# A change to a kernel

A Trainium2 kernel in Tile. Each change is traced through the code before it is run; then its result is given, and at the end why.

## The inputs

From the reference program:

~~~python
D_MODEL = 1024
BATCH = 1
SEQ = 1024
DEPTH = 1
PLE_DIM = 256
NORM_EPS = 1e-6
S5_WIDTH = 512
S5_GROUP = 16
S5_GROUPS = S5_WIDTH // S5_GROUP
S5_STATE = 64
S5_DT_MIN = 1e-3
S5_DT_MAX = 1e-1
LRU_WIDTH = 1280
LRU_HEADS = 10
LRU_HEAD_DIM = LRU_WIDTH // LRU_HEADS
LRU_C = 8.0
CONV_WIDTH = 4
IN_SPLITS = (
    S5_WIDTH,
    2 * S5_WIDTH,
    2 * S5_WIDTH + LRU_WIDTH,
    2 * S5_WIDTH + 2 * LRU_WIDTH,
    2 * S5_WIDTH + 2 * LRU_WIDTH + D_MODEL,
)
IN_COLS = 2 * S5_WIDTH + 2 * LRU_WIDTH + 2 * D_MODEL
kernel_name = 'hybrid_s5_rglru_gated_parallel'
~~~

The reference program's inputs, by name, type and shape:

~~~text
x: float32 [1, 1024, 1024]
p: float32 [1, 1, 1024, 256]
g_pre: float32 [1, 1024]
w_in: float32 [1, 1024, 5632]
s5_a_re: float32 [1, 32, 64]
s5_a_im: float32 [1, 32, 64]
s5_log_dt: float32 [1, 32]
s5_b_re: float32 [1, 32, 64, 16]
s5_b_im: float32 [1, 32, 64, 16]
s5_c_re: float32 [1, 32, 16, 64]
s5_c_im: float32 [1, 32, 16, 64]
s5_d: float32 [1, 512]
w_glu: float32 [1, 512, 1024]
w_bs: float32 [1, 512, 1024]
conv_w: float32 [1, 4, 1280]
conv_b: float32 [1, 1280]
lru_w_a: float32 [1, 10, 128, 128]
lru_b_a: float32 [1, 1280]
lru_w_x: float32 [1, 10, 128, 128]
lru_b_x: float32 [1, 1280]
lru_lambda: float32 [1, 1280]
w_bl: float32 [1, 1280, 1024]
w_out: float32 [1, 1024, 1024]
g_post: float32 [1, 1024]
w_ple: float32 [1, 256, 1024]
w_ple_gate: float32 [1, 1024, 1024]
~~~

## The kernel

This version passes the check below. Parts that the changes do not touch are left out, as marked.

~~~python
import math
from contextlib import ExitStack
import concourse.bass as bass
import concourse.tile as tile
from concourse import mybir
from concourse._compat import with_exitstack
from concourse.masks import make_identity
F32 = mybir.dt.float32
F32R = mybir.dt.float32r
I32 = mybir.dt.int32
AF = mybir.ActivationFunctionType
ALU = mybir.AluOpType
PSUM = bass.MemoryType.PSUM
DRAM = bass.MemoryType.DRAM
P = 128
NT = 1024
HT = 512
ND = 8
NS = 4
NL = 10
EPS = 1e-6
MAGIC = 12582912.0
# ... lines 23 to 25 left out
TWO_PI = (6.28125, 0.0019340515136718750, 1.2552365660667419e-06, -4.6957524e-10)
CPAR = (("g_pre", 8), ("g_post", 8), ("lam", 10), ("b_a", 10), ("b_x", 10), ("conv_b", 10), ("conv_w", 40))
SPAR = (("a_re", 48), ("a_im", 48), ("log_dt", 48), ("d_skip", 32), ("b", 1024), ("c", 1024))
PARTS = ("A11", "S2", "A12", "S3", "S1", "A22", "S4")
PARTS_EARLY_12 = ("A11", "S2", "A12", "S1", "S3", "S4", "A22")
def weight_plan():
    blocks, quads = [], []
    def chunk(names):
        first = len(blocks)
        blocks.extend(names)
        return (first, len(names))
    def cut(c):
        for o in range(0, c[1], 4):
            quads.append(("plain", c, o, min(4, c[1] - o)))
    def col(name, m, ks):
        return [(name, k, m) for k in ks]
    def plain(names):
        for o in range(0, len(names), 8):
            cut(chunk(names[o:o + 8]))
    def pairs(name, rows, nk, gates=None, parts=PARTS):
        h = nk // 2
        lo, hi = range(h), range(h, nk)
        c0 = chunk([b for ks in (lo, hi) for r in rows for b in col(name, r[0], ks)])
        c1 = chunk([b for ks in (lo, hi) for r in rows for b in col(name, r[1], ks)])
        for n, part in enumerate(parts):
            quads.append((part, c0, c1, 4))
            if n == 0 and gates is not None:
                plain([("w_a", gates, 0), ("w_x", gates, 0)])
    for m in range(0, ND, 2):
        plain(col("w_ple", m, range(2)) + col("w_ple", m + 1, range(2)))
    for m in range(0, NS, 2):
        for ks in (range(4), range(4, ND)):
            plain(col("w_in", m, ks) + col("w_in", m + 1, ks))
    for m in (36, 38, 40, 42, 28, 30, 32, 34, 4):
        pairs("w_in", [(m, m + 1)], ND)
    for m in range(NL):
        pairs("w_in", [(8 + m, 18 + m)], ND, m - 1 if m else None, PARTS_EARLY_12)
    pairs("w_in", [(6, 7)], ND, NL - 1)
    for d in range(ND):
        if d == 3:
            for js in ((0, 2), (1, 3)):
                pairs("w_glu", [(4 + j, j) for j in js], NS)
        if d == 0:
            for ks in (range(0, 4), range(4, 8), range(8, 10)):
                plain(col("w_bl", 0, ks) + col("w_bl", 1, ks))
        elif d > 1:
            for ks in (range(0, 8), range(8, 10)):
                plain(col("w_bl", d, ks))
    for d in range(0, ND, 4):
        pairs("w_bs", [(d, d + 1), (d + 2, d + 3)], NS)
    for ks in (range(4), range(4, 8)):
        for m in (0, 4):
            cut(chunk(col("w_out", m, ks) + col("w_out", m + 2, ks)))
    rows = [[chunk(col("w_out", m + i, range(ND))) for i in range(2)] for m in range(0, ND, 2)]
    for c0, c1 in rows:
        quads.extend((part, (c0[0], 4), c1, 4) for part in ("O2", "S3", "A22"))
    for c0, c1 in rows:
        quads.extend((part, c0, c1, 4) for part in ("O1", "O4"))
    cs = [chunk(col("w_ple_gate", m, range(ND))) for m in range(ND)]
    for _ in range(2):
        for c in cs:
            cut(c)
    return blocks, quads
BLOCKS, QUADS = weight_plan()
FIRST = {"A11": 6, "O2": 2, "O1": 1}
class Weights:
    RING = 6
    RAW = 4
    def __init__(self, ctx, tc, src):
        self.nc = tc.nc
        self.src = src
        self.rawp = ctx.enter_context(tc.tile_pool(name="wraw", bufs=self.RAW))
        self.tmp = ctx.enter_context(tc.tile_pool(name="wtmp", bufs=1))
        self.ring = ctx.enter_context(tc.tile_pool(name="wring", bufs=self.RING))
        self.raws = {}
        self.live = [[], []]
        self.loads = 0
        self.fetched = 0
        self.ready = []
        self.done = []
        self.sums = {}
        self.pos = 0
    def load(self, c):
        if c[1] == 2:
            t = self.tmp.tile([P, 2 * P], F32, tag="rawg", name=f"wraw{self.loads}")
        else:
            t = self.rawp.tile([P, 8 * P], F32, tag="raw", name=f"wraw{self.loads}")
        self.loads += 1
        self.nc.sync.dma_start(t[:, :c[1] * P], self.src[:, c[0] * P:(c[0] + c[1]) * P])
        return t
    def fetch(self, upto):
        while self.fetched <= min(upto, len(QUADS) - 1):
            q = QUADS[self.fetched]
            need = 2 if q[0] in FIRST else 1 if q[0] == "plain" and q[2] == 0 else 0
            small = need == 1 and q[1][1] == 2
            live = self.live[small] = [i for i in self.live[small] if i >= len(self.done)]
            if need + len(live) > (1 if small else self.RAW):
                return
            if need:
                last = self.fetched + (FIRST[q[0]] if need == 2 else 1 if q[1][1] > 4 else 0)
                last += q[0] == "A11" and self.fetched + 1 < len(QUADS) and QUADS[self.fetched + 1][0] == "plain"
                live += [last] * need
                self.raws[self.fetched] = [self.load(c) for c in q[1:1 + need]]
            elif q[0] == "plain":
                self.raws[self.fetched] = self.raws[self.fetched - 1]
            self.fetched += 1
    def sum(self, upto):
        G = self.nc.gpsimd
        while len(self.ready) <= min(upto, len(QUADS) - 1):
            i = len(self.ready)
            self.fetch(i)
            q = QUADS[i]
            s = self.sums
            def add(name, a, b, op, into=None):
                if into is None:
                    s[name] = self.tmp.tile([P, HT], F32, tag=name, name=f"w{name}_{i}")
                else:
                    s[name] = s[into]
                G.tensor_tensor(s[name], s[a], s[b], op)
            if q[0] == "plain":
                _, c, o, n = q
                self.ready.append((self.raws[i][0][:, o * P:(o + n) * P], n))
                continue
            if q[0] in FIRST:
                r0, r1 = self.raws[i]
                s.update(A11=r0[:, :HT], A12=r0[:, HT:], A21=r1[:, :HT], A22=r1[:, HT:])
            if q[0] in ("S2", "O2", "O1"):
                add("S1", "A21", "A22", ALU.add)
            if q[0] in ("S2", "O2", "O4"):
                add("S2", "S1", "A11", ALU.subtract)
            if q[0] in ("S4", "O4"):
                add("S4", "A12", "S2", ALU.subtract, "S2")
            if q[0] == "S3":
                add("S3", "A11", "A21", ALU.subtract, "A21")
            self.ready.append((s[q[0].replace("O", "S")], 4))
    def make(self, upto):
        nc = self.nc
        while len(self.done) <= min(upto, len(QUADS) - 1):
            i = len(self.done)
            self.sum(i)
            src, n = self.ready[i]
            t = self.ring.tile([P, 2, 4, P], F32R, tag="q", name=f"wq{i}")
            hi = t[:, 0].rearrange("p b m -> p (b m)")[:, :n * P]
            lo = t[:, 1].rearrange("p b m -> p (b m)")[:, :n * P]
            nc.scalar.activation(hi, src, AF.Copy)
            nc.gpsimd.tensor_tensor(lo, src, hi.bitcast(F32), ALU.subtract)
            self.done.append(t)
    def next(self):
        self.make(self.pos)
        t = self.done[self.pos]
        n = QUADS[self.pos][3]
        self.pos += 1
        return [(t[:, 0, b, :], t[:, 1, b, :]) for b in range(n)]
    def ahead(self, held=1):
        n = self.pos + self.RING - 1 - held
        self.make(n)
        self.fetch(n + 8)
        self.sum(n + 2)
# ... lines 184 to 193 left out
):
    nc = tc.nc
    V, S, G, T = nc.vector, nc.scalar, nc.gpsimd, nc.tensor
    const = ctx.enter_context(tc.tile_pool(name="const", bufs=1))
    dram = ctx.enter_context(tc.tile_pool(name="dram", bufs=1, space=DRAM))
    pp = ctx.enter_context(tc.tile_pool(name="pp", bufs=6, space=PSUM))
    px = ctx.enter_context(tc.tile_pool(name="px", bufs=2, space=PSUM))
    W = Weights(ctx, tc, w)
    pages = ctx.enter_context(tc.tile_pool(name="pages", bufs=1))
    page_pool = {i: pages for i in range(14)}
    def page(i, name, dt=F32R):
        return page_pool[i].tile([P, 2 * NT], dt, tag=f"pg{i}", name=name)
    ple_d = dram.tile([ND, P, NT], F32, name="ple_d")
    sgl_d = dram.tile([ND, P, NT], F32, name="sgl_d")
    sgs_d = dram.tile([ND, P, NT], F32, name="sgs_d")
    sil_d = dram.tile([NS, P, NT], F32, name="sil_d")
    ms_d = dram.tile([ND, P, NT], F32, name="ms_d")
    yl_d = dram.tile([NL, P, NT], F32, name="yl_d")
    u_d = dram.tile([NS, 8, 16, 8, P], F32, name="u_d")
    y_d = dram.tile([NS, 8, 16, 8, P], F32, name="y_d")
    def cst(shape, name, value=None, dt=F32):
        t = const.tile(shape, dt, name=name)
        if value is not None:
            V.memset(t, value)
        return t
# ... lines 219 to 232 left out
    HALF = [slice(0, HT), slice(HT, NT)]
    def split(hi, lo, src, eng=None):
        S.activation(hi, src, AF.Copy)
        (eng or V).tensor_tensor(lo, src, hi.bitcast(F32), ALU.subtract)
    def three(ps, wb, xb, start, stop, more=False):
        (wh, wl), (xh, xl) = wb, xb
        T.matmul(ps, wh, xh, start=start, stop=False, skip_group_check=more)
        T.matmul(ps, wh, xl, start=False, stop=False, skip_group_check=more)
        T.matmul(ps, wl, xh, start=False, stop=stop, skip_group_check=more)
    def bank(name):
        return pp.tile([P, HT], F32, tag="pp", name=name)
    bg = []
    def tick():
        for g in list(bg):
            if next(g, bg) is bg:
                bg.remove(g)
    def drain():
        while bg:
            tick()
    def plain(nk, rhs, name, halves=(0, 1), wblocks=None):
        ps = {h: bank(f"ps_{name}_{h}") for h in halves}
        k = 0
        while k < nk:
            if wblocks is None:
                W.ahead()
            for wb in (wblocks or W.next()):
                for h in halves:
                    three(ps[h], wb, rhs(k, h), k == 0, k == nk - 1)
                k += 1
            if wblocks is None:
                tick()
        return ps
    def two(nk, rhs, name, pre=lambda k: None):
        ps = [[bank(f"ps_{name}{t}_{h}") for h in range(2)] for t in range(2)]
        for k0 in range(0, nk, 4):
            wb = W.next()
            if k0 + 4 <= nk:
                wb += W.next()
            n = len(wb) // 2
            for k in range(k0, k0 + n):
                pre(k)
# ... lines 274 to 280 left out
    def strassen(ops, kh, npr, pool, name, dest, done, early_12=False, post=lambda: None):
        rng = range(npr)
        def run(op, banks, start):
            W.ahead()
            q = W.next()
            for i in rng:
                for k in range(kh):
                    three(banks[i], q[i * kh + k], ops[op](k), start and k == 0, k == kh - 1, not start)
            tick()
        def banks(n):
            return [bank(f"{name}{n}{i}") for i in rng]
        xs = banks("X")
        run("B11", xs, True)
        u2 = pool if isinstance(pool, list) else [
            pool.tile([P, HT], F32, tag=f"u2{i}", name=f"{name}u2{i}", bufs=1) for i in rng]
        for i in rng:
            S.activation(u2[i], xs[i], AF.Copy)
        post()
        ys = banks("Y")
        run("T2", ys, True)
        for i in rng:
            V.tensor_tensor(u2[i], u2[i], ys[i], ALU.add)
        post()
        run("B21", xs, False)
        for i in rng:
            done(i, "11", xs[i])
        post()
        mid = [("T3", banks("Z"), "21", "T4"), ("T1", banks("W"), "12", "B22")]
        if early_12:
            mid.reverse()
        c22 = [dest(i, "22") for i in rng]
        for n, (op, bs, _, _) in enumerate(mid):
            run(op, bs, True)
            for i in rng:
                V.tensor_tensor(c22[i], c22[i] if n else u2[i], bs[i], ALU.add)
                if n:
                    done(i, "22", c22[i])
            post()
        for n, (_, bs, which, op) in enumerate(mid):
            run(op, bs, False)
            for i in rng:
                c = dest(i, which)
                c = u2[i] if n and c is None else c
                V.tensor_tensor(c, u2[i], bs[i], ALU.add)
                done(i, which, c)
            post()
    def build_ops(q, ops, lo_eng):
        q11, q12, q21, q22 = q
        split(*ops["B11"], q11, lo_eng())
        split(*ops["B22"], q22, lo_eng())
        yield
        V.tensor_tensor(q11, q12, q11, ALU.subtract)
        V.tensor_tensor(q12, q22, q12, ALU.subtract)
        V.tensor_tensor(q22, q22, q11, ALU.subtract)
        split(*ops["T2"], q22, lo_eng())
        yield
        split(*ops["B21"], q21, lo_eng())
        V.tensor_tensor(q21, q21, q22, ALU.subtract)
        split(*ops["T3"], q12, lo_eng())
        yield
        split(*ops["T1"], q11, lo_eng())
        split(*ops["T4"], q21, lo_eng())
        yield
    def tok_rstd(v, ssq, n, name, res, diag):
        nch = n // P
        ps = px.tile([P, HT], F32, tag="px", name=f"pst_{name}")
        for c in range(nch):
            T.matmul(ps[:, c:c + 1], ssq[:, c * P:(c + 1) * P], ones[:, 0:1], start=True, stop=True)
        yield
        v = v.rearrange("p (i n) -> p i n", i=4)
# ... lines 351 to 359 left out
        for h in range(n // HT):
            pb = px.tile([P, HT], F32, tag="px", name=f"psb_{name}_{h}")
# ... lines 362 to 365 left out
            for c in range(4):
                cc = 4 * h + c
                T.matmul(pb[:, c * P:(c + 1) * P], ones, diag[:, cc, :], start=True, stop=True)
            res.append(pb)
        yield
    def pexp(take, src, n):
# ... lines 372 to 391 left out
        return e, m1
    def quarter(t):
        return t.rearrange("p (k n) -> p k n", n=HT)
    tc.swap_default_side()
    u2x = ExitStack()
    u2p = u2x.enter_context(tc.tile_pool(name="u2p", bufs=1))
    s5x = ExitStack()
    sk = s5x.enter_context(tc.tile_pool(name="sk", bufs=1))
    pctx = ExitStack()
    prob = pctx.enter_context(tc.tile_pool(name="prob", bufs=1))
    pro = pctx.enter_context(tc.tile_pool(name="pro", bufs=1))
    x_half = [pool.tile([P, 4, NT], F32, name=f"xt{i}") for i, pool in enumerate((pro, prob))]
    def xt(k, s=slice(0, NT)):
        return x_half[k // 4][:, k % 4, s]
    def two_rows(i, name, dt=F32):
        return page(i, name, dt).rearrange("p (k n) -> p k n", k=2)
    sdp = two_rows(9, "sdp")
    ssq = sdp[:, 0]
    pf, p_hi, p_lo = two_rows(12, "pf"), two_rows(3, "p_hi", F32R), two_rows(6, "p_lo", F32R)
    sqs = [two_rows(i, f"sqs{i}") for i in (0, 1)]
    ple_sb = [two_rows(i, f"ple_sb{i}") for i in (4, 5, 13, 2)]
    scratch = page(8, "scratch", F32)
    NPAR = sum(n for _, n in SPAR)
    NPT = NPAR - 2048
    pt = scratch[:, :NPT]
    braw = page(7, "braw", F32)
    ET = mybir.EngineType
    ctx.enter_context(tc.manual_schedule(engines={ET.PE, ET.DVE, ET.Activation, ET.Pool}))
    sgn = sk.tile([P, 1], F32, name="sgn")
    bb = sk.tile([P, 2, 512], F32, name="bb")
    d_skip = sk.tile([16, 32], F32, name="d_skip")
    r8 = sk.tile([P, 16], F32, name="r8")
    sinp = sk.tile([P, 160], F32, name="sinp")
    cosp = sk.tile([P, 160], F32, name="cosp")
    pw = sk.tile([P, 2, 9, 32], F32, name="pw")
    toep = sk.tile([P, 4, P], F32, name="toep")
    tq = sk.tile([P, 4, 32], F32, name="tq")
    G.memset(toep, 0.0)
    G.memset(sgn, 1.0)
    G.memset(sgn[64:], -1.0)
    def load_x(ks):
        for k in ks:
            nc.sync.dma_start(xt(k), x[k * P:(k + 1) * P, :])
# ... lines 435 to 454 left out
    def g32(t):
        return t.rearrange("p (g c) -> p g c", g=32)
# ... lines 457 to 461 left out
        def take(n):
            used[0] += n
            assert used[0] <= 2 * NT
            return scratch[:, used[0] - n:used[0]]
# ... lines 466 to 510 left out
        S.activation(sn, ph, AF.Sin, scale=0.5)
        S.activation(cs, ph, AF.Sin, scale=-0.5, bias=halfpi)
# ... lines 513 to 555 left out
        def wide(t, sign):
            if sign:
                s_ = take(32)
                G.tensor_tensor(s_, t, sgn.to_broadcast([P, 32]), ALU.mult)
                t = s_
            return t.unsqueeze(2).to_broadcast([P, 32, 16])
# ... lines 562 to 573 left out
    def prep_steps(n):
        for _ in range(n):
            next(prep, None)
    def prep_until(mark):
        while next(prep, mark) != mark:
            pass
    prep_steps(6)
    def square(k):
        sq = sqs[k % 2][:, k // 2 % 2] if k else ssq
        if k == 1:
            G.tensor_tensor(sq, xt(k), xt(k), ALU.mult)
        else:
            S.activation(sq, xt(k), AF.Square)
        if k:
            for h in range(2) if k == ND - 1 else (slice(None),):
                s = HALF[h] if k == ND - 1 else h
                V.tensor_tensor(ssq[:, s], ssq[:, s], sq[:, s], ALU.add)
    rb = []
    stats = tok_rstd(pro.tile([P, 4 * ND], F32, name="rs_pre"), ssq, NT, "pre", rb, sdp[:, 1])
# ... lines 593 to 599 left out
        ps = plain(2, lambda k, h: (p_hi[:, k, HALF[h]], p_lo[:, k, HALF[h]]), f"ple{m}",
                   wblocks=wb[2 * (m % 2):2 * (m % 2) + 2])
# ... lines 602 to 617 left out
    def hplain(k, h):
        hi, lo = hq[f"B{1 + k // 4}{1 + h}"]
        return hi[:, k % 4, :], lo[:, k % 4, :]
    def h_hi(k):
        for h in range(2):
            xs = xt(k, HALF[h])
            V.scalar_tensor_tensor(xs, xs, gpre[:, k:k + 1], rb[h], ALU.mult, ALU.mult)
            S.activation(hplain(k, h)[0], xs, AF.Copy)
    def h_build(k):
        if k == 0:
            h_hi(0)
        if k + 1 < ND:
            h_hi(k + 1)
        for h in range(2):
            hi, lo = hplain(k, h)
            (G if h and k in (1, 3) else V).tensor_tensor(lo, xt(k, HALF[h]), hi.bitcast(F32), ALU.subtract)
        if k == ND - 1:
            prep_until("den")
    def u_out(m, ps, tile):
        for h in range(2):
            up = tile(h).rearrange("p (j k) -> p j k", j=8)
            S.activation(up.rearrange("p j k -> p k j"), ps[h].rearrange("p (k j) -> p k j", j=8), AF.Copy)
            nc.sync.dma_start(
                u_d[m].rearrange("g c j k -> (g c) j k")[:, :, 64 * h:64 * h + 64], up)
    ups = quarter(page(9, "ups", F32))
    for t, ps in enumerate(two(ND, hplain, "u0", h_build)):
        u_out(t, ps, lambda h: ups[:, 2 * t + h, :])
    def t_sum(k):
        q11, q12, q21, q22 = (xt(4 * (a // 2) + k, HALF[a % 2]) for a in range(4))
        V.tensor_tensor(q11, q12, q11, ALU.subtract)
        V.tensor_tensor(q12, q22, q12, ALU.subtract)
        V.tensor_tensor(q22, q22, q11, ALU.subtract)
        V.tensor_tensor(q21, q21, q22, ALU.subtract)
    def t_split(n, i0, a):
        hops[n] = [quarter(page(i0 + j, f"h{n}{j}")) for j in range(2)]
        for k in range(4):
            split(hops[n][0][:, k, :], hops[n][1][:, k, :], xt(4 * (a // 2) + k, HALF[a % 2]))
# ... lines 655 to 676 left out
    u_out(2, u2, lambda h: pro.tile([P, HT], F32, tag=f"up{h}", name=f"up{h}"))
# ... lines 678 to 680 left out
    ev = s5x.enter_context(tc.tile_pool(name="ev", bufs=2))
    wk = s5x.enter_context(tc.tile_pool(name="wk", bufs=1))
    cc = wk.tile([P, 2, 512], F32, tag="cc", name="cc")
# ... lines 684 to 688 left out
    def s5_table(hb):
        i0 = 2 * hb
        tt = wk.tile([P, 2, 2, P], F32, tag="tt", name=f"tt{hb}", bufs=2)
        s5["tt", hb] = tt
        sb = wk.tile([P, 2, 2, 64], F32, tag="sb", name=f"sb{hb}")
# ... lines 694 to 707 left out
    def powers(t, hb, sl):
        return t[:, sl, 4 * hb:4 * hb + 4].rearrange("p d g -> p g d").unsqueeze(3)
    def s5_out_weights(hb):
        if hb == 0:
            G.tensor_tensor(cc[:, 0], cc[:, 0], sgn.to_broadcast([P, 512]), ALU.mult)
        ca = wk.tile([P, 4, 9, 16], F32, tag="ca", name=f"ca{hb}", bufs=2)
        s5["ca", hb] = ca
        t9 = wk.tile([P, 576], F32, tag="kt", name=f"t9_{hb}").rearrange("p (g d c) -> p g d c", g=4, d=9)
        pr, pi = (powers(t, hb, slice(0, 9)).to_broadcast([P, 4, 9, 16]) for t in (pw_r, pw_i))
        c1, c2 = (t[:, 4 * hb:4 * hb + 4, :].unsqueeze(2).to_broadcast([P, 4, 9, 16]) for t in (c_1, c_2))
        G.tensor_tensor(ca, pr, c1, ALU.mult)
        G.tensor_tensor(t9, pi, c2, ALU.mult)
        G.tensor_tensor(ca, ca, t9, ALU.subtract)
    def s5_main(hb, table, before):
        b, i0, g0 = hb // 2, 2 * hb, 4 * (hb % 2)
        ta = wk.tile([P, 2, 2, P], F32, tag="ta", name=f"ta{hb}")
        tb = wk.tile([P, 2, 2, P], F32, tag="tb", name=f"tb{hb}")
# ... lines 725 to 733 left out
        dec = wk.tile([P, 2, P], F32, tag="dec", name=f"dec{hb}")
        V.tensor_copy(dec, r8[:, i0:i0 + 2].unsqueeze(2).to_broadcast([P, 2, P]))
        V.memset(dec[:, :, 0:1], 0.0)
        dd = wk.tile([16, 4, 16], F32, tag="dd", name=f"dd{hb}")
# ... lines 738 to 742 left out
        U = wk.tile([P, 4, P], F32, tag="U", name=f"U{hb}")
        nc.sync.dma_start(U, u_d[b][g0:g0 + 4].rearrange("g c j k -> (c j) g k"))
        ps = px.tile([P, HT], F32, tag="px", name=f"pwin{hb}")
        for g in range(4):
            T.transpose(ps[:, g * P:(g + 1) * P], wt[:, g].rearrange("p c j -> p (c j)"), ident)
        win = wk.tile([P, 4, P], F32, tag="win", name=f"win{hb}")
        S.activation(win.rearrange("p g n -> p (g n)"), ps, AF.Copy)
        yield
        kt = wk.tile([P, 576], F32, tag="kt", name=f"kt{hb}")[:16, :HT].rearrange("p (g m) -> p g m", g=4)
        ps = px.tile([P, HT], F32, tag="px", name=f"pkt{hb}")
        for g in range(4):
            T.matmul(ps[:16, g * P:(g + 1) * P], bb_1[:, 4 * hb + g, :],
                     ca[:, g, 0:8, :].rearrange("p d c -> p (d c)"), start=True, stop=True)
        S.activation(kt.rearrange("p g m -> p (g m)"), ps[:16, :], AF.Copy)
        V.tensor_tensor(kt[:, :, 0:16], kt[:, :, 0:16], dd, ALU.add)
        for j in range(8):
            nc.sync.dma_start(toep[j::8, :, 16 * j:P], kt[:, :, 0:P - 16 * j])
        yield
        pin = px.tile([P, 2, 2, P], F32, tag="px", name=f"pin{hb}")
        for g in range(4):
            T.matmul(pin[:, g // 2, g % 2, :], win[:, g, :], U[:, g, :], start=True, stop=True)
        next(table, None)
        yield
        pq = wk.tile([P, 4, P], F32, tag="win", name=f"pq{hb}").rearrange("p (r i) n -> p r i n", r=2)
        for g2 in range(2):
            for r in range(2):
                S.activation(pq[64 * g2:64 * g2 + 64, r], pin[64 * r:64 * r + 64, :, g2, :], AF.Copy)
        q = wk.tile([P, 2, 2, P], F32, tag="q", name=f"q{hb}")
        cosb = tt[:, 0].unsqueeze(1).to_broadcast([P, 2, 2, P])
# ... lines 772 to 794 left out
        def finish():
            for _ in table:
                pass
            ysb = wk.tile([P, 4, P], F32, tag="ysb", name=f"ysb{hb}")
            ps = px.tile([P, HT], F32, tag="px", name=f"py{hb}")
            for g in range(4):
                o_ = ps[:, g * P:(g + 1) * P]
                T.matmul(o_, toep[:, g, :], U[:, g, :], start=True, stop=False)
                T.matmul(o_, ca[:, g, 1:9, :].rearrange("p d c -> p (d c)"), q[:, g // 2, g % 2, :],
                         start=False, stop=True)
            S.activation(ysb.rearrange("p g k -> p (g k)"), ps, AF.Gelu_apprx_tanh)
            nc.sync.dma_start(y_d[b][:, :, g0:g0 + 4].rearrange("j c g k -> (j c) g k"), ysb)
        return finish
    def s5_all():
        yield from s5_table(0)
        s5_out_weights(0)
        before = lambda: None
        for hb in range(8):
            before = yield from s5_main(hb, s5_table(hb + 1) if hb < 7 else iter(()), before)
        yield
        before()
    def ev_tile(name):
        return ev.tile([P, HT], F32, tag="c", name=name, bufs=4)
    def light(wm, m, dst, silu, pool, tmp):
        def dest(i, which):
            return tmp(f"c{which}_{wm}")
        def done(i, which, c):
            row, h = m + int(which[0]) - 1, int(which[1]) - 1
            t = c
            if which == "11" or silu:
                t = tmp(f"sg{which}_{wm}")
            S.activation(t, c, AF.Sigmoid)
            if silu:
                V.tensor_tensor(t, t, c, ALU.mult)
            nc.sync.dma_start(dst[row][:, HALF[h]], t)
        strassen(hop, 4, 1, u2p, f"L{wm}", dest, done)
    def u_last():
        u_out(3, u3, lambda h: ev_tile(f"up3{h}"))
        yield
    bg.append(u_last())
    bg.append(s5_all())
    for m in range(0, ND, 2):
        light(36 + m, m, sgl_d, False, ev, ev_tile)
    for m in range(0, ND, 2):
        light(28 + m, m, sgs_d, False, ev, ev_tile)
    light(4, 0, sil_d, True, ev, ev_tile)
    drain()
    s5x.close()
    lctx = ExitStack()
    l1 = lctx.enter_context(tc.tile_pool(name="l1", bufs=1))
    def lru_pair(m):
        xp = l1.tile([P, NT + 3], F32, tag="xp", name=f"xp{m}")
        c = l1.tile([P, NT], F32, tag="c", name=f"c{m}", bufs=2)
        g = l1.tile([P, NT], F32, tag="g", name=f"g{m}", bufs=2)
        w_ = [conv_w[:, 4 * m + j:4 * m + j + 1] for j in range(4)]
        def taps(h, js):
            cs = c[:, HALF[h]]
            for j in js:
                xs = xp[:, h * HT + j:h * HT + j + HT]
                if j == 3:
                    V.tensor_scalar(cs, xs, w_[3], conv_b[:, m:m + 1], ALU.mult, ALU.add)
                else:
                    V.scalar_tensor_tensor(cs, xs, w_[j], cs, ALU.mult, ALU.add)
        def dest(i, which):
            if which == "12":
                return xp[:, 3 + HT:]
            return g[:, HALF[int(which[1]) - 1]]
        def done(i, which, v):
            if which == "11":
                V.memset(xp[:, 0:3], 0.0)
                S.activation(xp[:, 3:3 + HT], v, AF.Copy)
                bg.append(lru_rest(m, taps, c, g))
            elif which == "12":
                taps(1, (3, 0, 1, 2))
        strassen(hop, 4, 1, u2p, f"R{m}", dest, done, True)
    def lru_rest(m, taps, c, g):
        taps(0, (3, 0))
# ... lines 872 to 874 left out
        chl = [l1.tile([P, 2, HT], F32R, tag=f"chl{h}", name=f"chl{m}{h}") for h in range(2)]
# ... lines 876 to 878 left out
        r = l1.tile([P, NT], F32, tag="r", name=f"r{m}")
        i = l1.tile([P, NT], F32, tag="i", name=f"i{m}")
        wb = W.next()
        def gates(h):
            for t, b, bias in ((r, wb[0], b_a), (i, wb[1], b_x)):
                ps = px.tile([P, HT], F32, tag="px", name=f"pg{m}{h}")
                three(ps, b, (chl[h][:, 0], chl[h][:, 1]), True, True)
                S.activation(t[:, HALF[h]], ps, AF.Sigmoid, bias=bias[:, m:m + 1])
        gates(0)
        split(chl[1][:, 0], chl[1][:, 1], c[:, HALF[1]])
        yield
        ta = l1.tile([P, NT], F32, tag="ta", name=f"lta{m}")
        sq = l1.tile([P, NT], F32, tag="sq", name=f"sq{m}")
# ... lines 892 to 894 left out
        S.activation(ta, r, AF.Tanh, scale=sp8[:, m:m + 1])
# ... lines 896 to 898 left out
        S.activation(r, r, AF.Exp, scale=nsp8[:, m:m + 1])
# ... lines 900 to 905 left out
        V.tensor_tensor_scan(sq, r, i, 0.0, ALU.mult, ALU.add)
        for _ in range(3 if m < NL - 1 else 1):
            yield
        V.tensor_tensor(g, sq, g, ALU.mult)
# ... lines 910 to 912 left out
    def op_pages(names, idx):
        t = {n: page(i, f"{names}{n}").rearrange("p (s k n) -> p s k n", s=2, k=2)
             for n, i in zip(("B11", "T2", "B21", "T3", "T1", "T4", "B22"), idx)}
        return t, {n: (lambda k, v=v: (v[:, 0, k, :], v[:, 1, k, :])) for n, v in t.items()}
    gops = {}
    gel = []
    def gel_load():
        for i in range(2):
            gel.append(page(i, f"gel{i}", F32).rearrange("p (k j c) -> p k j c", k=2, j=8))
        for b in range(NS):
            for g in range(8):
                nc.sync.dma_start(gel[b // 2][16 * g:16 * g + 16, b % 2], y_d[b][:, :, g].rearrange("j c k -> c j k"))
    yl = [None] * NL
    def yl_page(m):
        t = page(2 + m, f"yl{m}", F32).rearrange("p (s n) -> p s n", s=2)
        nc.sync.dma_start(t[:, 1], yl_d[m])
        yl[m] = t.bitcast(F32R)
        return t
    def yl_split(m, t):
        if m in (6, 8):
            S.activation(yl[m][:, 0], t[:, 1], AF.Copy)
        else:
            V.tensor_copy(yl[m][:, 0], t[:, 1])
        (G if m in (2,) else V).tensor_tensor(yl[m][:, 1], t[:, 1], t[:, 0], ALU.subtract)
    def yl_make():
        ts = []
        for pages_, splits in ((0, 0), (2, 0), (4, 0), (6, 1), (8, 2), (9, 3), (10, 4), (10, 7), (10, 8), (10, 10)):
            while len(ts) < pages_:
                ts.append(yl_page(len(ts)))
            if splits == 4:
                gel_load()
            while yl_done[0] < splits:
                yl_split(yl_done[0], ts[yl_done[0]])
                yl_done[0] += 1
            yield
    yl_done = [0]
    ylg = yl_make()
    bg.append(ylg)
    spare = []
    for tag, nb in (("xp", 1), ("c", 2)):
        t = l1.tile([P, NT + 3 if tag == "xp" else NT], F32, tag=tag, name=f"spare_{tag}", bufs=nb)
        spare += [t[:, HALF[0]], t[:, HALF[1]]]
    def spare_tile(name):
        spare.append(spare.pop(0))
        return spare[-1]
    light(6, 2, sil_d, True, l1, spare_tile)
    for gen in [g for g in bg if g is not ylg]:
        for _ in gen:
            pass
        bg.remove(gen)
    lctx.close()
    u2x.close()
    rp = ctx.enter_context(tc.tile_pool(name="rp", bufs=1))
    page_pool.update({i: rp for i in (14, 15, 16, 17, 18)})
    h2 = ctx.enter_context(tc.tile_pool(name="h2", bufs=1))
    def gel_build():
        while ylg in bg:
            yield
        gt, gop = op_pages("ge", range(12, 19))
        gops.update(gop)
        gq = [gel[a // 2][:, :, :, 64 * (a % 2):64 * (a % 2) + 64].rearrange("p k j c -> p k c j")
              for a in range(4)]
        yield from build_ops(
            gq, {n: [v[:, s].rearrange("p k (c j) -> p k c j", j=8) for s in range(2)] for n, v in gt.items()},
            lambda: V)
    def ylr(k, h):
        return yl[k][:, 0, HALF[h]], yl[k][:, 1, HALF[h]]
    def bl(ds):
        gs = {}
        for d in ds:
            for h in range(2):
                gs[d, h] = h2.tile([P, HT], F32, tag=f"g{d % 2}{h}", name=f"blg{d}{h}")
                nc.sync.dma_start(gs[d, h], sgl_d[d][:, HALF[h]])
        ps = two(NL, ylr, "bl") if len(ds) > 1 else [plain(NL, ylr, f"bl{ds[0]}")]
        for t, d in enumerate(ds):
            for h in range(2):
                V.tensor_tensor(gs[d, h], gs[d, h], ps[t][h], ALU.mult)
                nc.sync.dma_start(ms_d[d][:, HALF[h]], gs[d, h])
    bg.append(gel_build())
    bl((0, 1))
    bl((2,))
    drain()
    ysf = [page(i, f"ysf{i}", F32).rearrange("p (k n) -> p k n", k=2) for i in range(2)]
    for js, kk in (((0, 2), 0), ((1, 3), 1)):
        for i in range(2):
            nc.sync.dma_start(ysf[i][:, kk, :], sil_d[js[i]])
    et = quarter(page(11, "et", F32))
    ec = [h2.tile([P, HT], F32, tag=f"g0{i}", name=f"ec{i}") for i in range(2)]
    def glu(kk):
        def dest(i, which):
            return {"12": None, "22": ec[i], "21": et[:, 2 + i, :]}[which]
        def done(i, which, v):
            y = ysf[i][:, kk, HALF[int(which[1]) - 1]]
            if which[0] == "1":
                t = et[:, 2 + i, :]
                S.activation(t, v, AF.Sigmoid)
                V.tensor_tensor(y, y, t, ALU.mult)
            if which == "21":
                V.tensor_tensor(y, y, v, ALU.mult)
            elif which == "12":
                V.tensor_tensor(y, y, ec[i], ALU.mult)
        strassen(gops, 2, 2, [et[:, i, :] for i in range(2)], f"E{kk}", dest, done)
    glu(0)
    glu(1)
    yt, yop = op_pages("ys", range(12, 19))
    def ys_build():
        t = yl_page(NL - 1)
        yield
        yl_split(NL - 1, t)
        for kk in range(2):
            yield from build_ops([ysf[a // 2][:, kk, HALF[a % 2]] for a in range(4)],
                                 {n: [v[:, s, kk, :] for s in range(2)] for n, v in yt.items()}, lambda: V)
    bg.append(ys_build())
    for d in range(3, ND):
        bl((d,))
    drain()
    mpg = ((12, 13, 14, 15), (7, 8, 9, 10))
    def quads8(idx, name):
        t = [[quarter(page(idx[2 * s + q], f"{name}{s}{q}")) for q in range(2)] for s in range(2)]
        return lambda s, k: t[s][k // 4][:, k % 4, :]
    mg = {q: quarter(page(i, f"mg{q}", F32)) for q, i in ((11, 3), (21, 4), (12, 5), (22, 6))}
    mop = {}
    def op(name, i):
        mop[name] = [quarter(page(i + s, f"m{name}{s}")) for s in range(2)]
    def op_split(name, k, src, eng=None):
        split(mop[name][0][:, k, :], mop[name][1][:, k, :], src, eng)
    op("B11", 7)
    op("B21", 9)
    gsp = [quarter(page(i, f"gsp{i}", F32)) for i in (0, 11)]
    mlp = quarter(page(1, "mlp", F32))
    ftp = quarter(page(2, "ftp", F32))
    slot = [0, 0]
    todo, late, mls = [], [], []
    def prefetch():
        while len(mls) < min(len(todo), 3):
            _, _, row, h = todo[len(mls)]
            slot[1] += 1
            ml = mlp[:, slot[1] % 4, :]
            nc.sync.dma_start(ml, ms_d[row][:, HALF[h]])
            mls.append(ml)
    def merge(n):
        for _ in range(min(n, len(todo))):
            g, v, row, h = todo.pop(0)
            ml = mls.pop(0)
            prefetch()
            if v is not None:
                V.tensor_tensor(g, g, v, ALU.mult)
            m_ = mg[10 * (1 + row // 4) + 1 + h][:, row % 4, :]
            (G if row % 4 == 1 else V).tensor_tensor(m_, g, ml, ALU.add)
            if h:
                continue
            hi, lo = (t[:, row % 4, :] for t in mop[f"B{1 + row // 4}1"])
            S.activation(hi, m_, AF.Copy)
            late.append((lo, m_, hi.bitcast(F32)))
            if len(late) > 1:
                V.tensor_tensor(*late.pop(0), ALU.subtract)
    for d in range(0, ND, 4):
        def dest(i, which, d=d):
            return None if which == "12" else ftp[:, 2 * int(which[1]) - 2 + i, :]
        def done(i, which, v, d=d):
            row, h = d + 2 * i + int(which[0]) - 1, int(which[1]) - 1
            n = slot[0] = slot[0] + 1
            g = gsp[n // 4 % 2][:, n % 4, :]
            nc.sync.dma_start(g, sgs_d[row][:, HALF[h]])
            if which == "11":
                V.tensor_tensor(g, g, v, ALU.mult)
                v = None
            todo.append((g, v, row, h))
            prefetch()
        u2 = [h2.tile([P, HT], F32, tag=f"g{d // 4}{i}", name=f"Fu{i}{d}") for i in range(2)]
        strassen(yop, 2, 2, u2, f"F{d}", dest, done, post=lambda: merge(1 + len(todo) // 4))
    x1p = []
    def x1(k, h):
        return x1p[k // 2][:, k % 2, HALF[h]]
    def out_ops():
        while todo:
            merge(2)
            yield
        while late:
            V.tensor_tensor(*late.pop(0), ALU.subtract)
        tmp = quarter(page(1, "mtmp", F32))
        op("T2", 12)
        for k in range(4):
            q11, q12, q21, q22 = (mg[q][:, k, :] for q in (11, 12, 21, 22))
            t2 = tmp[:, k, :]
            V.tensor_tensor(q11, q12, q11, ALU.subtract)
            V.tensor_tensor(q12, q22, q12, ALU.subtract)
            V.tensor_tensor(t2, q22, q11, ALU.subtract)
            op_split("T2", k, t2)
            V.tensor_tensor(q21, q21, t2, ALU.subtract)
            yield
        for name, i, q, eng in (("T3", 14, 12, G), ("T4", 16, 21, V), ("T1", 7, 11, V), ("B22", 9, 22, V)):
            op(name, i)
            for k in range(4):
                op_split(name, k, mg[q][:, k, :], eng if k % 2 else V)
            yield
        for i in (3, 4, 5, 6):
            x1p.append(page(i, f"x1{i}", F32).rearrange("p (k n) -> p k n", k=2))
        for k in range(ND):
            nc.sync.dma_start(x1p[k // 2][:, k % 2], x[k * P:(k + 1) * P, :])
    bg.append(out_ops())
    mix = {1: [None] * 2, 0: [None] * 2}
    sq = [h2.tile([P, HT], F32, tag=f"g{i}0", name=f"sq{i}") for i in range(2)]
    ssq = [h2.tile([P, HT], F32, tag=f"g{i}1", name=f"ssq{i}") for i in range(2)]
    counts = [0, 0]
    def mixt(row, h):
        if mix[h][row // 4] is None:
            mix[h][row // 4] = quarter(page(((0, 2), (18, 11))[h][row // 4], f"mix{h}{row // 4}", F32))
        return mix[h][row // 4][:, row % 4, :]
    def square(h, src):
        n = counts[h]
        counts[h] += 1
        if n == 0:
            S.activation(ssq[h], src, AF.Square)
        else:
            S.activation(sq[n % 2], src, AF.Square)
            V.tensor_tensor(ssq[h], ssq[h], sq[n % 2], ALU.add)
    def product(ps, name, start):
        W.ahead()
        hi, lo = mop[name]
        for k, wb in enumerate(W.next()):
            three(ps, wb, (hi[:, k, :], lo[:, k, :]), start and k == 0, k == 3, not start)
        tick()
    xs = [bank(f"oX{p}") for p in range(4)]
    for p_ in range(4):
        product(xs[p_], "B11", True)
        S.activation(mixt(2 * p_, 1), xs[p_], AF.Copy)
    for p_ in range(4):
        product(xs[p_], "B21", False)
        S.activation(mixt(2 * p_, 0), xs[p_], AF.Copy)
        square(0, xs[p_])
    for p_ in range(4):
        u = mixt(2 * p_, 1)
        ps = bank(f"oY{p_}")
        product(ps, "T2", True)
        V.tensor_tensor(u, u, ps, ALU.add)
        ps = bank(f"oZ{p_}")
        product(ps, "T3", True)
        V.tensor_tensor(mixt(2 * p_ + 1, 1), u, ps, ALU.add)
        product(ps, "T4", False)
        c = mixt(2 * p_ + 1, 0)
        V.tensor_tensor(c, u, ps, ALU.add)
        square(0, c)
    drain()
    x1hl = {}
    def post_half(h):
        out_ = []
        yield
        yield from tok_rstd(dg[:, 2, 32 * h:32 * h + 32], ssq[h], HT, f"post{h}", out_, dg[:, h, :])
        rb = out_[0]
        x1hl[h] = hl = quads8(mpg[h], f"x1hl{h}")
        for k in range(ND):
            mk = mixt(k, h)
            V.tensor_tensor(mk, mk, rb, ALU.mult)
            V.scalar_tensor_tensor(x1(k, h), mk, gpost[:, k:k + 1], x1(k, h), ALU.mult, ALU.add)
            split(hl(0, k), hl(1, k), x1(k, h))
            yield
    def gate_half(h, hl):
        for m in range(ND):
            pl = plp[:, m % 4, :]
            nc.sync.dma_start(pl, ple_d[m][:, HALF[h]])
            ps = plain(ND, lambda k, _: (hl(0, k), hl(1, k)), f"pg{h}{m}", (h,))[h]
            sb = sbp[:, m % 4, :]
            S.activation(sb, ps, AF.Sigmoid)
            V.tensor_tensor(sb, sb, pl, ALU.mult)
            V.tensor_tensor(sb, sb, x1(m, h), ALU.add)
            nc.sync.dma_start(out[m * P:(m + 1) * P, HALF[h]], sb)
    dg = quarter(page(1, "diags", F32))
    bg.append(post_half(0))
    for p_ in range(4):
        ps = bank(f"oW{p_}")
        product(ps, "T1", True)
        for row, name in ((2 * p_ + 1, None), (2 * p_, "B22")):
            if name:
                product(ps, name, False)
            c = mixt(row, 1)
            V.tensor_tensor(c, c, ps, ALU.add)
            square(1, c)
    plp, sbp = (quarter(page(i, n, F32)) for i, n in ((16, "plp"), (17, "sbp")))
    drain()
    bg.append(post_half(1))
    gate_half(0, x1hl[0])
    drain()
    gate_half(1, x1hl[1])
def kernel(**inputs):
    import numpy as np
    import concourse.bacc as bacc
    from concourse.bass_utils import run_bass_kernel_spmd
    a = {n: np.asarray(v) for n, v in inputs.items()}
    def cols(v):
        return v.reshape(-1, P).T
    blocks = []
    for nm, k, m in BLOCKS:
        if nm in ("w_a", "w_x"):
            blocks.append(a["lru_" + nm][0, k])
        else:
            blocks.append(a[nm][0, k * P:(k + 1) * P, m * P:(m + 1) * P])
    def states(v):
        return np.concatenate([np.tile(v.T, (2, 1)), v.reshape(16, P).T], axis=1)
    def stacked(re, im):
        def rows(t):
            return t.transpose(1, 0, 2).reshape(64, 512)
        return np.concatenate([np.concatenate([rows(t) for t in (re, im)]),
                               np.concatenate([rows(t) for t in (im, re)])], axis=1)
    v = {
        "g_pre": cols(a["g_pre"][0]),
        "g_post": cols(a["g_post"][0]),
        "lam": cols(a["lru_lambda"][0]),
        "b_a": cols(a["lru_b_a"][0]),
        "b_x": cols(a["lru_b_x"][0]),
        "conv_b": cols(a["conv_b"][0]),
        "conv_w": a["conv_w"][0].reshape(4, NL, P).transpose(2, 1, 0).reshape(P, NL * 4),
        "a_re": states(a["s5_a_re"][0]),
        "a_im": states(a["s5_a_im"][0]),
        "log_dt": states(np.repeat(a["s5_log_dt"][0][:, None], 64, axis=1)),
        "d_skip": np.tile(a["s5_d"][0].reshape(32, 16).T, (8, 1)),
        "b": stacked(a["s5_b_re"][0], a["s5_b_im"][0]),
        "c": stacked(*(a["s5_c_" + r][0].transpose(0, 2, 1) for r in ("re", "im"))),
    }
    arrays = {
        "x_t": a["x"][0].T,
        "p_t": a["p"][0, 0].T,
        "w_blocks": np.concatenate(blocks, axis=1),
        "cpar": np.concatenate([v[n] for n, _ in CPAR], axis=1),
        "spar": np.concatenate([v[n] for n, _ in SPAR], axis=1),
    }
    arrays = {n: np.ascontiguousarray(t) for n, t in arrays.items()}
    nc = bacc.Bacc("TRN2", target_bir_lowering=False, num_devices=1)
    aps = [
        nc.dram_tensor(n, t.shape, mybir.dt.from_np(t.dtype), kind="ExternalInput").ap()
        for n, t in arrays.items()
    ]
    aps.append(nc.dram_tensor("out_t", (NT, NT), F32, kind="ExternalOutput").ap())
    with tile.TileContext(nc) as tc:
        tile_hybrid_trunk(tc, *aps)
    r = run_bass_kernel_spmd(nc, [arrays], core_ids=[0])
    return np.ascontiguousarray(r.results[0]["out_t"].T)[None]
~~~

## The check

Each version is built for the chip and then run in the instruction-level simulator with its race detector on. The run must end, and the outputs must be finite and agree with the reference within bounds. A version can fail by a data race, a semaphore race, a deadlock, NaN or inf, wrong values, a read of memory that it has not written, or a refusal by the build. The simulator fills memory that was never written with NaN and refuses most reads of bytes that still belong to an earlier tile. Tile gives a tile its slot at its first write; tiles of one tag take their slots in the order in which the code first writes them, while other ready work may be reordered; a deadlock over slots is found when the kernel is built.

## Change 1, to the kernel above

~~~diff
--- before.py
+++ after.py
@@ -73,21 +73,23 @@
                 plain(col("w_bl", d, ks))
     for d in range(0, ND, 4):
         pairs("w_bs", [(d, d + 1), (d + 2, d + 3)], NS)
-    for ks in (range(4), range(4, 8)):
-        for m in (0, 4):
-            cut(chunk(col("w_out", m, ks) + col("w_out", m + 2, ks)))
-    rows = [[chunk(col("w_out", m + i, range(ND))) for i in range(2)] for m in range(0, ND, 2)]
-    for c0, c1 in rows:
-        quads.extend((part, (c0[0], 4), c1, 4) for part in ("O2", "S3", "A22"))
-    for c0, c1 in rows:
-        quads.extend((part, c0, c1, 4) for part in ("O1", "O4"))
+    def outs(m, ks):
+        cut(chunk(col("w_out", m, ks) + col("w_out", m + 2, ks)))
+    lo, hi = range(4), range(4, 8)
+    for m, ks in ((0, lo), (4, lo), (0, hi)):
+        outs(m, ks)
+    for m in range(0, ND, 2):
+        c0, c1 = (chunk(col("w_out", m + i, range(ND))) for i in range(2))
+        quads.extend((part, c0, c1, 4) for part in ("O2", "S3", "S1", "S4"))
+    for m, ks in ((1, hi), (5, hi), (4, hi)):
+        outs(m, ks)
     cs = [chunk(col("w_ple_gate", m, range(ND))) for m in range(ND)]
     for _ in range(2):
         for c in cs:
             cut(c)
     return blocks, quads
 BLOCKS, QUADS = weight_plan()
-FIRST = {"A11": 6, "O2": 2, "O1": 1}
+FIRST = {"A11": 6, "O2": 3}
 class Weights:
     RING = 6
     RAW = 4
@@ -136,6 +138,8 @@
             self.fetch(i)
             q = QUADS[i]
             s = self.sums
+            if q[0] == "O2" and len(self.done) < i:
+                return
             def add(name, a, b, op, into=None):
                 if into is None:
                     s[name] = self.tmp.tile([P, HT], F32, tag=name, name=f"w{name}_{i}")
@@ -149,11 +153,10 @@
             if q[0] in FIRST:
                 r0, r1 = self.raws[i]
                 s.update(A11=r0[:, :HT], A12=r0[:, HT:], A21=r1[:, :HT], A22=r1[:, HT:])
-            if q[0] in ("S2", "O2", "O1"):
+            if q[0] in ("S2", "O2"):
                 add("S1", "A21", "A22", ALU.add)
-            if q[0] in ("S2", "O2", "O4"):
                 add("S2", "S1", "A11", ALU.subtract)
-            if q[0] in ("S4", "O4"):
+            if q[0] == "S4":
                 add("S4", "A12", "S2", ALU.subtract, "S2")
             if q[0] == "S3":
                 add("S3", "A11", "A21", ALU.subtract, "A21")
@@ -1026,7 +1029,7 @@
     for d in range(3, ND):
         bl((d,))
     drain()
-    mpg = ((12, 13, 14, 15), (7, 8, 9, 10))
+    mpg = ((7, 8, 9, 10), (12, 13, 14, 15))
     def quads8(idx, name):
         t = [[quarter(page(idx[2 * s + q], f"{name}{s}{q}")) for q in range(2)] for s in range(2)]
         return lambda s, k: t[s][k // 4][:, k % 4, :]
@@ -1092,20 +1095,27 @@
             V.tensor_tensor(*late.pop(0), ALU.subtract)
         tmp = quarter(page(1, "mtmp", F32))
         op("T2", 12)
+        op("T3", 14)
         for k in range(4):
-            q11, q12, q21, q22 = (mg[q][:, k, :] for q in (11, 12, 21, 22))
-            t2 = tmp[:, k, :]
+            q11, q12, q22 = (mg[q][:, k, :] for q in (11, 12, 22))
             V.tensor_tensor(q11, q12, q11, ALU.subtract)
-            V.tensor_tensor(q12, q22, q12, ALU.subtract)
-            V.tensor_tensor(t2, q22, q11, ALU.subtract)
-            op_split("T2", k, t2)
-            V.tensor_tensor(q21, q21, t2, ALU.subtract)
-            yield
-        for name, i, q, eng in (("T3", 14, 12, G), ("T4", 16, 21, V), ("T1", 7, 11, V), ("B22", 9, 22, V)):
+            G.tensor_tensor(q12, q22, q12, ALU.subtract)
+            V.tensor_tensor(tmp[:, k, :], q22, q11, ALU.subtract)
+            op_split("T2", k, tmp[:, k, :])
+            if k:
+                op_split("T3", k - 1, mg[12][:, k - 1, :])
+            if k % 2:
+                yield
+        op_split("T3", 3, mg[12][:, 3, :])
+        yield
+        for name, i, q in (("T1", 16, 11), ("B22", 7, 22), ("T4", 9, 21)):
             op(name, i)
             for k in range(4):
-                op_split(name, k, mg[q][:, k, :], eng if k % 2 else V)
-            yield
+                if name == "T4":
+                    V.tensor_tensor(mg[q][:, k, :], mg[q][:, k, :], tmp[:, k, :], ALU.subtract)
+                op_split(name, k, mg[q][:, k, :])
+                if k % 2:
+                    yield
         for i in (3, 4, 5, 6):
             x1p.append(page(i, f"x1{i}", F32).rearrange("p (k n) -> p k n", k=2))
         for k in range(ND):
@@ -1137,22 +1147,27 @@
     for p_ in range(4):
         product(xs[p_], "B11", True)
         S.activation(mixt(2 * p_, 1), xs[p_], AF.Copy)
-    for p_ in range(4):
+        if p_ > 1:
+            S.activation(mixt(2 * p_, 0), xs[p_], AF.Copy)
+    for p_ in range(2):
         product(xs[p_], "B21", False)
         S.activation(mixt(2 * p_, 0), xs[p_], AF.Copy)
         square(0, xs[p_])
     for p_ in range(4):
-        u = mixt(2 * p_, 1)
+        u, c21, c22 = mixt(2 * p_, 1), mixt(2 * p_ + 1, 0), mixt(2 * p_ + 1, 1)
         ps = bank(f"oY{p_}")
         product(ps, "T2", True)
         V.tensor_tensor(u, u, ps, ALU.add)
         ps = bank(f"oZ{p_}")
         product(ps, "T3", True)
-        V.tensor_tensor(mixt(2 * p_ + 1, 1), u, ps, ALU.add)
-        product(ps, "T4", False)
-        c = mixt(2 * p_ + 1, 0)
-        V.tensor_tensor(c, u, ps, ALU.add)
-        square(0, c)
+        V.tensor_tensor(c21, u, ps, ALU.add)
+        ps = bank(f"oW{p_}")
+        product(ps, "T1", True)
+        V.tensor_tensor(c22, c21, ps, ALU.add)
+        square(1, c22)
+        product(ps, "B22", False)
+        V.tensor_tensor(u, u, ps, ALU.add)
+        square(1, u)
     drain()
     x1hl = {}
     def post_half(h):
@@ -1178,22 +1193,18 @@
             V.tensor_tensor(sb, sb, x1(m, h), ALU.add)
             nc.sync.dma_start(out[m * P:(m + 1) * P, HALF[h]], sb)
     dg = quarter(page(1, "diags", F32))
-    bg.append(post_half(0))
-    for p_ in range(4):
-        ps = bank(f"oW{p_}")
-        product(ps, "T1", True)
-        for row, name in ((2 * p_ + 1, None), (2 * p_, "B22")):
-            if name:
-                product(ps, name, False)
-            c = mixt(row, 1)
-            V.tensor_tensor(c, c, ps, ALU.add)
-            square(1, c)
+    bg.append(post_half(1))
+    for name, row in (("T4", 1), ("T4", 3), ("T4", 5), ("T4", 7), ("B21", 4), ("B21", 6)):
+        c, ps = mixt(row, 0), bank(f"oV{row}")
+        product(ps, name, True)
+        V.tensor_tensor(c, c, ps, ALU.add)
+        square(0, c)
     plp, sbp = (quarter(page(i, n, F32)) for i, n in ((16, "plp"), (17, "sbp")))
     drain()
-    bg.append(post_half(1))
+    bg.append(post_half(0))
+    gate_half(1, x1hl[1])
+    drain()
     gate_half(0, x1hl[0])
-    drain()
-    gate_half(1, x1hl[1])
 def kernel(**inputs):
     import numpy as np
     import concourse.bacc as bacc
~~~

### Trace

1. Hunks in order.
- `weight_plan`: the w_out quads become six plain ones, four groups of `("O2", "S3", "S1", "S4")`, then six plain ones. `FIRST["O2"]` becomes 3 and "O1" goes.
- `sum`: a guard returns before an "O2" quad unless all earlier quads are made; the "O1"/"O4" cases go. Touches tmp tags S1, S2 and raw.
- `mpg`: the page sets of the two halves swap.
- `out_ops`: T2 on pages 12, 13; T3 on 14, 15; T1 on 16, 17; B22 on 7, 8; T4 on 9, 10.
- Products: B21 runs early for p_ 0 and 1 only; T2, T3, T1, B22 run per row pair; T4 and the other two B21 products come last, in new banks `oV`.
- Tail: `post_half(1)` and `gate_half(1, ...)` now come first.

2. Do weights match products? The plan gives rows 0, 2, 4, 6 low K (B11 four times), rows 0, 2 high K (B21 twice), then S2, S3, S1, S4 for each pair, then rows 1, 3, 5, 7 high K, then rows 4, 6 high K. The code consumes B11 ×4, B21 ×2, per pair T2, T3, T1, B22, then T4 for rows 1, 3, 5, 7, then B21 for rows 4, 6. The orders match, quad for quad.

3. Is the algebra kept? u = X + S2·T2; `c21` = u + S3·T3; `c22` = `c21` + S1·T1; then `ps` adds S4·B22 and u becomes u + S1·T1 + S4·B22. The tail adds A22·T4 to `c21`, and A12·B21 to rows 4 and 6, whose X copy is stored by `if p_ > 1`. The squares follow the final values: eight per half, two plus six for half 0. This closes.

4. Can the sum tiles jam? With an O2 at quad j, S1 and S2 are written at j, S4 overwrites S2 at j+3, and the next O2 at j+4 wants new S1 and S2 tiles, tag bufs 1. `ahead` makes up to n and sums to n+2, so without a guard j+4 could be summed while S4 at j+3 is unmade. `if q[0] == "O2" and len(self.done) < i: return` prevents that, and `make(i)` calls `sum(i)` with `len(self.done) == i`, so the guard then passes and `self.ready[i]` exists. S4 in place of S2 is summed at j+3 when j+1 or more is made, so S2's reader precedes it.

5. Do the raw slots suffice? An O2 holds two until j+3, which is the last read of A12 (S4). The next group needs two more: four in all, equal to `RAW`. For the plain quad at j+4, summed at the earliest when `len(self.done)` is j+3, two are live and one is added. At a forced O2 every earlier entry has a last below i. `raws[i]` therefore exists.

6. When are the leftover merges done? In each F pass `post` leaves two entries in `todo`. Product 1's tick merges those two; tick 2 finds `todo` empty, drains `late` and does T2 for k = 0, 1. The first write of `mixt(4, 0)` on page 2, after product 3, follows the last `ftp` reader; page 11 for `mixt(4, 1)` likewise follows `gsp`.

7. Are operands ready for their products? Tick 3 does T2 for k = 2, 3; tick 4 finishes T3; ticks 5 and 6 write T1; ticks 7 and 8 write B22; ticks 9 and 10 write T4. T2 is first used in product 7, T3 in 8, T1 in 9, B22 in 10. Each is traced before its reader.

8. Do the reused pages have finished owners? Pages 12 to 18 held the `ys` operands, all consumed by the two F passes. Page 7, 8 held B11, whose products are numbers 1 to 4; B22 is first written in tick 7. Those close. The remaining reuse is pages 9 and 10.

9. Who still reads pages 9 and 10 when T4 is placed there? `op("B21", 9)` made B21's two tiles with tags pg9 and pg10, in a pool with `bufs=1`. `("T4", 9, 21)` calls `op("T4", 9)`, which makes two more tiles of the same tags. `op` replaces only `mop["T4"]`; `mop["B21"]` still names the first tiles. Early readers of B21 are products 5 and 6, both before tick 9. But the tail list ends `("B21", 4), ("B21", 6)`, and `product` reads `hi, lo = mop[name]`, the old tiles. Those are products 27 and 28, counted as 6 + 16 + 4 T4 + 2.

10. Can anything order this? T4's first write, the `S.activation(hi, src, AF.Copy)` of `op_split` in tick 9 (the V subtraction before it writes mg), needs pg9's only slot. That slot is free once the B21 tile is released, and the release depends on every accessor, products 27 and 28 included. The engine order is fixed by `manual_schedule(engines={ET.PE, ET.DVE, ET.Activation, ET.Pool})`. On PE the four T4 products, 23 to 26, come before B21's last two and read the T4 tile. So T4's write waits for product 27 or 28, which sits behind product 23, which waits for T4's write. The Activation queue closes the loop sooner too: behind the blocked copy stand the weight copies of `make` that later products need. `manual_schedule` lists `ET.Activation`, so its order is fixed too and nothing written behind the blocked copy can pass it.

11. Could the old tile be released early, or T4 be skipped? `drain()` and the ticks always run `out_ops` to its end, and the T4 copies are traced in ticks 9 and 10, with no condition. B21's tail products are also unconditional. In the earlier plan all B21 products came before B22 took pages 9, 10, which is why that reuse held.

12. Remaining places. PSUM: four `xs`, then `oY`, `oZ`, `oW` rotate through six banks with the old readers traced earlier; `oV` the same. `mpg` half 1 on 12 to 15 follows the last T2 and T3 products; half 0 on 7 to 10 comes after all products. `plp`, `sbp` on 16, 17 follow T1. The new `G.tensor_tensor(q12, ...)` is a float32 subtract with SBUF operands, a form that `sum` already runs on GpSimd, so it is legal there. Inner lines of `tok_rstd` are left out and not needed here.

13. Weighing: arithmetic, weight order, sum tiles and raw slots hold. One fault stands, certain on every schedule: T4 takes the only slots of pg9 and pg10 while B21's last two products still lie behind T4's on PE. A slot cycle of this kind is found while the kernel is built, before any value or race could be examined. The forecast is a deadlock.

Verdict before the run: it deadlocks (chance of passing: 3 in 100).

### Result

The version deadlocked.

~~~text
DeadlockException: Deadlock detected!
Tile x14_6794 (needed by I-6799, InstDMACopy from kernel.py::1122) is waiting for a slot of tag 'pg4' of pool 'pages' (bufs=1); all of that tag's slots are held by mg21_6136.
Tile mT40_6734 (needed by I-6737, InstActivation from kernel.py::238) is waiting for a slot of tag 'pg9' of pool 'pages' (bufs=1); all of that tag's slots are held by mB210_6141.
Tile wraw92_6846 (needed by I-6847, InstDMACopy from kernel.py::116) is waiting for a slot of tag 'raw' of pool 'wraw' (bufs=4); all of that tag's slots are held by wraw88_6645, wraw89_6647, wraw90_6747, wraw91_6749.
Tile plp_7175 (needed by I-7201, InstDMACopy from kernel.py::1188) is waiting for a slot of tag 'pg16' of pool 'rp' (bufs=1); all of that tag's slots are held by mT10_6633.
If the tiles on a line above must be live at the same time, raise bufs= for their tag or give some of them another tag.
  line 1257, in kernel: with tile.TileContext(nc) as tc:
~~~

## Trying a fix

Steps 9 and 10 found this fault: `mT40_6734` wants `pg9`, held by `mB210_6141` for products 27 and 28. The lines for `x14_6794` (`pg4`, held by `mg21_6136`), `wraw92_6846` and `plp_7175` are work held up behind it. T4 needs pages other than B21's.

~~~diff
--- before.py
+++ after.py
@@ -1030,5 +1030,5 @@
         bl((d,))
     drain()
-    mpg = ((7, 8, 9, 10), (12, 13, 14, 15))
+    mpg = ((5, 6, 9, 10), (12, 13, 14, 15))
     def quads8(idx, name):
         t = [[quarter(page(idx[2 * s + q], f"{name}{s}{q}")) for q in range(2)] for s in range(2)]
@@ -1109,5 +1109,5 @@
         op_split("T3", 3, mg[12][:, 3, :])
         yield
-        for name, i, q in (("T1", 16, 11), ("B22", 7, 22), ("T4", 9, 21)):
+        for name, i, q in (("T1", 16, 11), ("B22", 7, 22), ("T4", 5, 21)):
             op(name, i)
             for k in range(4):
@@ -1117,8 +1117,4 @@
                 if k % 2:
                     yield
-        for i in (3, 4, 5, 6):
-            x1p.append(page(i, f"x1{i}", F32).rearrange("p (k n) -> p k n", k=2))
-        for k in range(ND):
-            nc.sync.dma_start(x1p[k // 2][:, k % 2], x[k * P:(k + 1) * P, :])
     bg.append(out_ops())
     mix = {1: [None] * 2, 0: [None] * 2}
@@ -1170,4 +1166,8 @@
         square(1, u)
     drain()
+    for i in (3, 4, 7, 8):
+        x1p.append(page(i, f"x1{i}", F32).rearrange("p (k n) -> p k n", k=2))
+    for k in range(ND):
+        nc.sync.dma_start(x1p[k // 2][:, k % 2], x[k * P:(k + 1) * P, :])
     x1hl = {}
     def post_half(h):
~~~

T4 takes pages 5 and 6, whose `mg` tiles are last read by tick 8. `x1` moves to 3, 4, 7, 8 and is loaded after B22's last product; half 0's operands take 5, 6, 9, 10, free after products 26 and 28. B21 keeps its pages throughout, and no page is added. The risk is a second fault hidden by the deadlock, in a left-out line or in the weight ring; the printed counts show none. Chance of passing: 88 in 100.

The patched version passed the check.

The run confirms that the slot cycle is gone and that no second fault was hidden behind it; the patched version was not run on a chip. The patch cures the fault: T4 and B21 own separate pages, and the product order of the change stands. It gives up the early tracing of the `x1` loads, which now come after product 22. Those for pages 3 and 4 could likely stay in `out_ops`; no run tested that.

## Why change 1 failed

The rule comes from the code and the message. Pool `pages` has `bufs=1`, and a page's slot returns only when its tile's last accessor is done, so neither that accessor nor any work placed ahead of it in its engine's fixed order may depend on the new tile's first write, or on work that stands behind that write in its own engine's fixed order. Before the change, all four B21 products were traced ahead of B22's take-over of pages 9 and 10.

On a chip. The build stops while the instructions are being ordered, so no program exists and nothing reaches a chip.

The trace in hindsight. Steps 9 and 10 decided it. The recount holds: 28 products, T4 at 23 to 26, B21 at 5, 6, 27 and 28, T4 copies in ticks 9 and 10, two entries left in `todo`.

One slip, in step 10: "waits for product 27 or 28". The slot needs both, since each reads the whole B21 pair.

The deadlock left the arithmetic, the `sum` guard and the raw slots of steps 2 to 5 untested. The patched version changes none of them and passed, which supports them. No deciding step rested on left-out lines or a guess.

To carry over. When a change moves some products of an operand to later, find the operand's last reader again, and check, for every tile that takes its single-slot tags, that neither this reader nor the work ahead of it in its fixed engine order needs the new tile's first write or anything that waits behind that write.
